# A change to a kernel

A Trainium2 kernel in Tile. Each change is traced through the code before it is run; then its result is given, and at the end why.

## The inputs

From the reference program:

~~~python
D_MODEL = 2048
BATCH = 1
SEQ = 512
DEPTH = 1
SWA_Q_HEADS = 32
SWA_KV_HEADS = 4
SWA_HEAD_DIM = 64
SWA_WINDOW = 128
SWA_BLOCK = 128
ROPE_THETA = 500000.0
ROPE_DIM = SWA_HEAD_DIM // 4
DN_K_HEADS = 16
DN_V_HEADS = 32
DN_HEAD_K = 128
DN_HEAD_V = 128
DN_CONV = 4
DN_CHUNK = 64
EPS = 1e-6
SWA_Q = SWA_Q_HEADS * SWA_HEAD_DIM
SWA_KV = SWA_KV_HEADS * SWA_HEAD_DIM
DN_KEY = DN_K_HEADS * DN_HEAD_K
DN_VAL = DN_V_HEADS * DN_HEAD_V
DN_CONV_CH = 2 * DN_KEY + DN_VAL
IN_SIZES = (SWA_Q, SWA_KV, SWA_KV, SWA_Q, DN_CONV_CH, DN_VAL, DN_V_HEADS, DN_V_HEADS, D_MODEL, D_MODEL)
IN_WIDTH = sum(IN_SIZES)
kernel_name = "hybrid_swa_sink_gated_deltanet_adaln"
_drawn_inputs = setup_inputs
def setup_inputs(seed: int = 0) -> dict:
    key = jax.random.key(seed)
    ks = jax.random.split(key, 20)
    D = D_MODEL
    nrm = jax.random.normal
    x = nrm(ks[0], (BATCH, SEQ, D), jnp.float32)
    c = nrm(ks[1], (BATCH, D), jnp.float32)
    offs = jax.random.randint(ks[2], (BATCH, 1), 0, 4096, dtype=jnp.int32)
    positions = (jnp.arange(SEQ, dtype=jnp.int32)[None, :] + offs).astype(jnp.int32)
    w_ada = nrm(ks[3], (DEPTH, D, 3 * D), jnp.float32) * (0.5 * D ** -0.5)
    b_ada = nrm(ks[4], (DEPTH, 3 * D), jnp.float32) * 0.01
    norm_w = 1.0 + 0.02 * nrm(ks[5], (DEPTH, D), jnp.float32)
    w_in = nrm(ks[6], (DEPTH, D, IN_WIDTH), jnp.float32) * (D ** -0.5)
    q_norm_w = 1.0 + 0.02 * nrm(ks[7], (DEPTH, SWA_HEAD_DIM), jnp.float32)
    k_norm_w = 1.0 + 0.02 * nrm(ks[8], (DEPTH, SWA_HEAD_DIM), jnp.float32)
    sinks = nrm(ks[9], (DEPTH, SWA_Q_HEADS), jnp.float32)
    conv_w = nrm(ks[10], (DEPTH, DN_CONV, DN_CONV_CH), jnp.float32) * 0.5
    a_log = jnp.log(jax.random.uniform(ks[11], (DEPTH, DN_V_HEADS), jnp.float32, 1.0, 16.0))
    dt = jnp.exp(jax.random.uniform(ks[12], (DEPTH, DN_V_HEADS), jnp.float32,
                                    float(np.log(1e-3)), float(np.log(1e-1))))
    dt_bias = dt + jnp.log(-jnp.expm1(-dt))
    dn_norm_w = 1.0 + 0.02 * nrm(ks[13], (DEPTH, DN_HEAD_V), jnp.float32)
    w_o_swa = nrm(ks[14], (DEPTH, SWA_Q, D), jnp.float32) * (SWA_Q ** -0.5)
    w_o_dn = nrm(ks[15], (DEPTH, DN_VAL, D), jnp.float32) * (DN_VAL ** -0.5)
    w_out = nrm(ks[16], (DEPTH, D, D), jnp.float32) * (D ** -0.5)
    return {"x": x, "c": c, "positions": positions, "w_ada": w_ada, "b_ada": b_ada,
            "norm_w": norm_w, "w_in": w_in, "q_norm_w": q_norm_w, "k_norm_w": k_norm_w,
            "sinks": sinks, "conv_w": conv_w, "a_log": a_log, "dt_bias": dt_bias,
            "dn_norm_w": dn_norm_w, "w_o_swa": w_o_swa, "w_o_dn": w_o_dn, "w_out": w_out}
def setup_inputs(seed=0):
    import zlib
    import numpy as np
    out = dict(_drawn_inputs(seed))
    spreads = {}
    factors = {'b_ada': 8.0,
     'norm_w': 8.0,
     'q_norm_w': 8.0,
     'k_norm_w': 8.0,
     'sinks': 8.0,
     'a_log': 2.78,
     'dn_norm_w': 8.0}
    for name, (base, spread) in spreads.items():
        noise = np.random.default_rng([zlib.crc32(name.encode()), seed]).standard_normal(out[name].shape)
        drawn = base * np.exp(spread * noise) if base else spread * noise
        out[name] = __import__('jax').numpy.asarray(drawn.astype(out[name].dtype))
    for name, factor in factors.items():
        out[name] = (out[name] * factor).astype(out[name].dtype)
    return out
~~~

## The kernel

This version passes the check below. Parts that the changes do not touch are left out, as marked.

~~~python
import math
from contextlib import ExitStack
import concourse.bass as bass
import concourse.tile as tile
from concourse import mybir
F32 = mybir.dt.float32
F32R = mybir.dt.float32r
I32 = mybir.dt.int32
AF = mybir.ActivationFunctionType
ALU = mybir.AluOpType
AX = mybir.AxisListType
PSUM = bass.MemoryType.PSUM
DRAM = bass.MemoryType.DRAM
P = 128
T = 512
D = 2048
KT = D // P
NTB = T // P
EPS = 1e-6
KH = 16
VH = 32
QH = 32
HD = 64
# ... lines 24 to 28 left out
NST = 3
STW = 4 * 320 + NST * 4 * P
class Layer:
# ... lines 32 to 38 left out
    def dump(self, name, ap):
        if name in self.dbg:
            self.nc.sync.dma_start(out=self.dbg[name], in_=ap)
    def split(self, hi, lo, src):
        self.nc.scalar.copy(out=hi, in_=src)
        self.nc.vector.tensor_tensor(out=lo, in0=src, in1=hi.bitcast(F32), op=ALU.subtract)
    def rsqrt(self, pool, x, n, tag):
# ... lines 46 to 50 left out
        for _ in range(3):
            nc.vector.scalar_tensor_tensor(out=t, in0=y, scalar=-0.5, in1=y, op0=ALU.mult, op1=ALU.mult)
# ... lines 53 to 74 stand in the diff
    def mm3(self, ps, w, x, first, last):
        nc = self.nc
        (wh, wl), (xh, xl) = w, x
# ... lines 78 to 93 stand in the diff
    def build(self):
        tc, nc, a = self.tc, self.nc, self.a
        with ExitStack() as es:
            self.const = es.enter_context(tc.tile_pool(name="const", bufs=1))
            self.dram = es.enter_context(tc.tile_pool(name="scratch", bufs=1, space=DRAM))
            self.dnc_es = ExitStack()
            self.dnc = self.dnc_es.enter_context(tc.tile_pool(name="dnc", bufs=1, side="right"))
            self.consts()
            self.hpool = es.enter_context(tc.tile_pool(name="h", bufs=1))
            hh = self.hh = self.hpool.tile([P, KT, T], F32R, name="hh")
            hl = self.hl = self.hpool.tile([P, KT, T], F32R, name="hl")
            with ExitStack() as st:
                self.startup(st)
            if self.stop == "startup":
# ... lines 108 to 132 stand in the diff
            self.attention()
# ... lines 134 to 136 left out
    def consts(self):
        nc, a, const = self.nc, self.a, self.const
        def load(name, shape, src, dt=F32):
# ... lines 140 to 152 left out
        self.dnwh = const.tile([P, 1], F32, name="dnwh")
        nc.vector.tensor_scalar(out=self.dnwh, in0=self.dnw, scalar1=0.5, scalar2=None, op0=ALU.mult)
        self.vtok_a = const.tile([P, NTB, 256], F32, name="vtok_a")
    def startup(self, st):
        tc, nc, a, const = self.tc, self.nc, self.a, self.const
        sp = st.enter_context(tc.tile_pool(name="st1", bufs=1))
        pa = st.enter_context(tc.tile_pool(name="st_acc", bufs=1, space=PSUM))
        pt = st.enter_context(tc.tile_pool(name="st_t", bufs=1, space=PSUM))
# ... lines 161 to 163 left out
        s2 = xs.enter_context(tc.tile_pool(name="stx", bufs=2))
        for tb in range(NTB):
            xt = s2.tile([P, D], F32, tag="xt", name="xt")
            nc.sync.dma_start(out=xt, in_=a["x"][tb * P : (tb + 1) * P, :])
            junk = s2.tile([P, D], F32, tag="junk", name="junk", bufs=1)
# ... lines 169 to 180 left out
        s2 = st.enter_context(tc.tile_pool(name="st2", bufs=2))
        ch = sp.tile([P, KT], F32, name="ch")
        nc.vector.tensor_scalar(out=ch, in0=self.cT, scalar1=0.5, scalar2=None, op0=ALU.mult)
        th = sp.tile([P, KT], F32, name="cth")
# ... lines 185 to 220 left out
            scale = sp.tile([P, 4], F32, tag="scale", name="scale", bufs=2)
# ... lines 222 to 256 left out
    def gates(self, sp, pt, bd):
        nc, a, dnc = self.nc, self.a, self.dnc
        S = [P, NTB, VH]
# ... lines 260 to 290 left out
        pg = pt.tile([P, 4, P], F32, tag="misc", name="pg")
# ... lines 292 to 297 left out
        self.kd = dnc.tile(S, F32, name="kd")
# ... lines 299 to 310 left out
        for src, dst in ((G, self.g_rows), (EG, self.eg_rows), (beta, self.b_rows)):
# ... lines 312 to 319 left out
    def conv(self, pool, ps, t, y):
        nc = self.nc
        w = self.convh[:, t, :]
        nc.scalar.activation(y, ps, AF.Copy, scale=w[:, 3:4])
# ... lines 324 to 327 left out
        th = pool.tile([P, T], F32, tag="th", name="th")
        nc.scalar.activation(th, y, AF.Tanh)
        nc.vector.scalar_tensor_tensor(out=y, in0=th, scalar=1.0, in1=y, op0=ALU.add, op1=ALU.mult)
    def deltanet(self):
        tc, nc, a = self.tc, self.nc, self.a
        dram = self.dram
        self.lt_d = dram.tile([2, 2, 16, 4, HD, HD], F32, name="lt_d")
        self.lab_d = dram.tile([VH, HD, 4, HD], F32, name="lab_d")
# ... lines 336 to 338 left out
        self.k_d = dram.tile([KH, P, T], F32, name="k_d")
        self.o_d = dram.tile([VH, P, T], F32, name="o_d")
        with ExitStack() as ps:
            self.pmm = ps.enter_context(tc.tile_pool(name="pmm", bufs=2, space=PSUM))
# ... lines 343 to 384 stand in the diff
        ss = wk.tile([P, NTB], F32, tag="ss", name="ss")
        nc.vector.tensor_scalar(out=ss, in0=pss, scalar1=EPS, scalar2=None, op0=ALU.add)
# ... lines 387 to 418 stand in the diff
        nc.gpsimd.affine_select(
# ... lines 420 to 427 stand in the diff
            s = slice(k2 * HD, (k2 + 1) * HD)
            nc.sync.dma_start(
                out=A[s].rearrange("u j i -> u (j i)"), in_=self.lt_d[b, k2].rearrange("h c j i -> (h c) (j i)")
            )
            nc.sync.dma_start(
                out=bet[s],
                in_=self.b_rows.rearrange("h (c k i) -> k (h c) i", c=4, k=2)[k2, b * HD : (b + 1) * HD, :],
            )
        nb = wk.tile([P, HD], F32, tag="nbet", name="nbet", bufs=1)
# ... lines 437 to 443 stand in the diff
            t = tmp[:, : m * n].rearrange("p (j i) -> p j i", j=m)
            eng.tensor_tensor(
                out=t,
                in0=A[:, m : m + 1, m + 1 :].to_broadcast([P, m, n]),
                in1=A[:, :m, m : m + 1].to_broadcast([P, m, n]),
# ... lines 449 to 455 stand in the diff
            eng.tensor_copy(out=t, in_=A[:HD, :, q * 16 : (q + 1) * 16].rearrange("u j i -> u i j"))
# ... lines 457 to 486 stand in the diff
        nc.sync.dma_start(out=kT, in_=self.kT_d[g])
        sq = wk.tile([P, T], F32, tag="th", name="sq")
        nc.scalar.activation(sq, q, AF.Square)
        pss = self.psm.tile([P, NTB], F32, tag="ss", name="pss")
        for c in range(NTB):
# ... lines 492 to 510 stand in the diff
            qd.append(qe)
            b, hl = h // 16, h % 16
            t = self.tt[h % 4]
            for k2 in range(2):
                s = slice(k2 * HD, (k2 + 1) * HD)
                nc.sync.dma_start(out=t[s, :, s], in_=self.ts_d[b, k2, hl].rearrange("c j i -> j c i"))
# ... lines 517 to 528 stand in the diff
                nc.tensor.matmul(pu[0:HD, e, c, :], lhsT=Y[HD:P, e, c, :], rhs=TT[e][HD:P, c, HD:P], start=True, stop=True)
        for e in range(2):
            nc.vector.tensor_tensor(
                out=TT[e][0:HD, :, HD:P],
                in0=pu[0:HD, e],
# ... lines 534 to 539 stand in the diff
        for c in range(NTB):
            if c:
                pp = self.psc.tile([P, 2, P], F32, tag="sc", name="pp")
                nc.tensor.matmul(pp, lhsT=kT[:, sl(c)], rhs=S, start=True, stop=True)
                r = wk.tile([P, 2, P], F32, tag="r", name="r", bufs=1)
                for e in range(2):
                    nc.vector.scalar_tensor_tensor(
# ... lines 547 to 562 stand in the diff
                    nc.vector.tensor_scalar(
# ... lines 564 to 569 stand in the diff
                if c == 0:
                    nc.vector.tensor_copy(out=Sn, in_=pd)
                else:
                    for e in range(2):
                        nc.vector.scalar_tensor_tensor(
                            out=Sn[:, e, :], in0=S[:, e, :], scalar=self.egl[:, c, 2 * g + e : 2 * g + e + 1],
# ... lines 576 to 594 stand in the diff
                out=ms[:, e, :], in0=osq[:, e, :], scalar=1.0 / P, in1=epsq, op0=ALU.mult, op1=ALU.add
            )
# ... lines 597 to 602 stand in the diff
            nc.vector.tensor_tensor(out=z[e], in0=pt, in1=z[e], op=ALU.mult)
# ... lines 604 to 615 stand in the diff
                for kt in range(KT):
                    raw = wk.tile([P, T], F32, tag="oraw", name="oraw")
# ... lines 618 to 636 stand in the diff
        posi = wk.tile([P, T], I32, tag="r0", name="posi", bufs=1)
        nc.sync.dma_start(out=posi, in_=a["positions"].partition_broadcast(P))
        fr = keep.tile([P, 1], F32, name="freq")
# ... lines 640 to 662 left out
    def rope(self, wk, x):
# ... lines 664 to 669 left out
# ... lines 670 to 685 stand in the diff
            nc.sync.dma_start(out=blk, in_=a["k_blk"])
            mask = keep.tile([P, 2 * P], F32, name="mask")
            nc.sync.dma_start(out=mask, in_=a["k_mask"])
            sink = keep.tile([P, QH], F32, name="sink")
            nc.sync.dma_start(out=sink, in_=a["sinks"].partition_broadcast(P))
            qw = keep.tile([P, 1], F32, name="qw")
            nc.sync.dma_start(out=qw, in_=a["qnw"])
# ... lines 693 to 705 stand in the diff
                    nc.tensor.matmul(pss, lhsT=blk, rhs=sq, start=True, stop=True)
                    ms = rwk.tile([P, T], F32, tag="kms", name="kms")
                    nc.vector.tensor_scalar(out=ms, in0=pss, scalar1=1.0 / HD, scalar2=EPS, op0=ALU.mult, op1=ALU.add)
                    rk = self.rsqrt(rwk, ms, T, "ark")
                    k = rwk.tile([P, T], F32, tag="ak", name="ak")
                    nc.vector.scalar_tensor_tensor(out=k, in0=ps, scalar=kw, in1=rk, op0=ALU.mult, op1=ALU.mult)
                    self.rope(rwk, k)
                    for e in range(2):
                        d = keep.tile([P, T], F32, name=f"kd{2 * t + e}")
# ... lines 715 to 737 stand in the diff
            for tb in range(NTB):
                nc.tensor.matmul(
                    pss[:, tb, 2 * p : 2 * p + 2], lhsT=sq[:, tb * P : (tb + 1) * P], rhs=blk[:, 0 : HD + 1 : HD],
# ... lines 741 to 743 left out
            qs.append(q)
        ss = wk.tile([P, NTB * 8], F32, tag="ss", name="ss")
        nc.vector.tensor_scalar(
# ... lines 747 to 759 stand in the diff
            isl = slice(i * P, (i + 1) * P)
            r = rs[:, i, :]
            mx = wk.tile([P, 8], F32, tag="mx", name="mx")
            sm = {}
            for pp in range(2):
                for e in range(2):
                    b = slice(e * HD, (e + 1) * HD)
                    ps = self.psS.tile([P, 2, 2 * P], F32, tag="S", name="S")
                    t = wk.tile([P, 2, 2 * P], F32, tag="sm", name="sm", bufs=5)
                    for j in range(2):
# ... lines 770 to 773 left out
                        sm[2 * (2 * pp + j) + e] = t[:, j, :]
                    nc.vector.tensor_tensor(
                        out=t[:, :, k0:], in0=ps[:, :, k0:], in1=mask[:, k0:].unsqueeze(1).to_broadcast([P, 2, nk]),
                        op=ALU.add,
# ... lines 778 to 783 stand in the diff
            es = wk.tile([P, 8], F32, tag="es", name="es")
            nc.vector.tensor_tensor(out=es, in0=sk, in1=mx, op=ALU.subtract)
            nc.scalar.activation(es, es, AF.Exp)
            nc.vector.tensor_scalar(out=mx, in0=mx, scalar1=-1.0, scalar2=None, op0=ALU.mult)
            den = wk.tile([P, 8], F32, tag="den", name="den")
            for h in range(8):
                t = sm[h][:, k0:]
                nc.scalar.activation(
                    t, t, AF.Exp, scale=r[:, h : h + 1], bias=mx[:, h : h + 1], accum_out=den[:, h : h + 1]
                )
            nc.vector.tensor_tensor(out=den, in0=den, in1=es, op=ALU.add)
            nc.vector.reciprocal(out=den, in_=den)
# ... lines 796 to 801 stand in the diff
                for kb in kbs:
# ... lines 803 to 805 left out
                    if kb:
# ... lines 807 to 834 stand in the diff
            for cg in range(4):
# ... lines 836 to 842 stand in the diff
                        kt = 4 * u + kk
                        for tb in range(NTB):
                            tsl = slice(tb * P, (tb + 1) * P)
                            self.mm3(pss[tb], (yh[:, kt, tsl], yl[:, kt, tsl]), (hi[:, s], lo[:, s]), kt == 0, kt == KT - 1)
                for tb in range(NTB):
# ... lines 848 to 850 left out
# ... lines 851 to 876 stand in the diff
# ... lines 877 to 912 left out
    half = 8
# ... lines 914 to 925 left out
    blk = (n[:, None] // HD == n[None, :] // HD).astype(np.float32)
# ... lines 927 to 950 left out
~~~

## The check

Each version is built for the chip and then run in the instruction-level simulator with its race detector on. The run must end, and the outputs must be finite and agree with the reference within bounds. A version can fail by a data race, a semaphore race, a deadlock, NaN or inf, wrong values, a read of memory that it has not written, or a refusal by the build. The simulator fills memory that was never written with NaN and refuses most reads of bytes that still belong to an earlier tile. Tile gives a tile its slot at its first write; tiles of one tag take their slots in the order in which the code first writes them, while other ready work may be reordered; a deadlock over slots is found when the kernel is built.

## Change 1, to the kernel above

~~~diff
--- before.py
+++ after.py
@@ -53,22 +53,67 @@
             nc.vector.tensor_tensor(out=t, in0=t, in1=x, op=ALU.mult)
             nc.vector.scalar_tensor_tensor(out=y, in0=t, scalar=1.5, in1=y, op0=ALU.add, op1=ALU.mult)
         return y
+    def beside(self, gen, rate=1.0, queue="dn"):
+        self.side.setdefault(queue, []).append([gen, rate, 0.0])
+    def pump(self):
+        for q in self.side.values():
+            if not q:
+                continue
+            q[0][2] += q[0][1]
+            while q and q[0][2] >= 1.0:
+                q[0][2] -= 1.0
+                if next(q[0][0], True):
+                    q.pop(0)
+    def drain(self, queue):
+        for gen, _, _ in self.side.get(queue, []):
+            for _ in gen:
+                pass
+        self.side[queue] = []
+    def plan(self):
+        a, jobs = self.a, []
+        wi = lambda name, t: jobs.append((name, a["w_ch"][t]))
+        for g in range(NST, KH):
+            wi(f"k{g}", 16 + g)
+        for j in range(KT):
+            wi(f"mb{j}", 96 + j)
+        for g in range(KH):
+            wi(f"q{g}", g)
+            for e in (2 * g, 2 * g + 1):
+                wi(f"v{e}", 32 + e)
+            for e in (2 * g, 2 * g + 1):
+                wi(f"z{e}", 64 + e)
+        ma = lambda r: [wi(f"ma{j}", 146 + j) for j in r]
+        ma(range(0, 3))
+        for half in range(2):
+            jobs += [(f"od{half}_{j}", a["w_od"][half, j]) for j in range(KT)]
+            ma(range(3 + 2 * half, 5 + 2 * half))
+        for t in range(2):
+            wi(f"ak{t}", 128 + t)
+        for n in range(4):
+            for j in range(4):
+                wi(f"aq{4 * n + j}", 112 + 4 * n + j)
+            for j in range(4):
+                wi(f"ag{4 * n + j}", 130 + 4 * n + j)
+        ma(range(7, 16))
+        jobs += [(f"os{j}", a["w_os"][j]) for j in range(KT)]
+        jobs += [(f"out{c}_{u}", a["w_out"][c, u]) for c in range(4) for u in range(4)]
+        self.jobs, self.ready, self.fetched, self.used = jobs, [], 0, 0
     def fetch(self, upto):
         nc = self.nc
         while self.fetched < min(upto, len(self.jobs)):
-            src, n = self.jobs[self.fetched]
-            raw = self.wraw.tile([P, n], F32, tag="raw", name="raw")
+            src = self.jobs[self.fetched][1]
+            raw = self.wraw.tile([P, 2048], F32, tag="raw", name="raw")
             nc.sync.dma_start(out=raw, in_=src)
             parts = []
-            for o in range(0, n, 1024):
-                w = min(1024, n - o)
-                hi = self.whl.tile([P, w], F32R, tag="whi", name="whi")
-                lo = self.whl.tile([P, w], F32R, tag="wlo", name="wlo")
-                self.split(hi, lo, raw[:, o : o + w])
+            for o in range(0, 2048, 1024):
+                hi = self.whl.tile([P, 1024], F32R, tag="whi", name="whi")
+                lo = self.whl.tile([P, 1024], F32R, tag="wlo", name="wlo")
+                self.split(hi, lo, raw[:, o : o + 1024])
                 parts.append((hi, lo))
             self.ready.append(parts)
             self.fetched += 1
-    def weights(self):
+    def weights(self, name):
+        assert self.jobs[self.used][0] == name, (self.jobs[self.used][0], name)
         self.fetch(self.used + 2)
         self.used += 1
         return self.ready.pop(0)
@@ -78,16 +123,22 @@
         nc.tensor.matmul(ps, lhsT=wh, rhs=xh, start=first, stop=False)
         nc.tensor.matmul(ps, lhsT=wh, rhs=xl, start=False, stop=False)
         nc.tensor.matmul(ps, lhsT=wl, rhs=xh, start=False, stop=last)
-    def channel_tile(self, xh, xl, n=1, k0=0):
+    def channel_tile(self, name, xh=None, xl=None):
+        xh, xl = (self.hh, self.hl) if xh is None else (xh, xl)
         ps = self.pmm.tile([P, T], F32, tag="mm", name="mm")
-        for u in range(n):
-            parts = self.weights()
-            for kt in range(16):
-                hi, lo = parts[kt // 8]
-                s = slice((kt % 8) * P, (kt % 8) * P + P)
-                k = k0 + u * 16 + kt
-                self.mm3(ps, (hi[:, s], lo[:, s]), (xh[:, k, :], xl[:, k, :]), u == 0 and kt == 0, u == n - 1 and kt == 15)
+        parts = self.weights(name)
+        for kt in range(KT):
+            hi, lo = parts[kt // 8]
+            s = slice((kt % 8) * P, (kt % 8) * P + P)
+            self.mm3(ps, (hi[:, s], lo[:, s]), (xh[:, kt, :], xl[:, kt, :]), kt == 0, kt == KT - 1)
+            if kt % 2:
+                self.pump()
         return ps
+    def merge_gate(self, name, j, dst):
+        ps = self.channel_tile(f"{name}{j}")
+        th = self.gwk.tile([P, T], F32, tag="mth", name="mth")
+        self.nc.scalar.activation(th, ps, AF.Tanh, scale=0.5)
+        self.nc.sync.dma_start(out=dst[j], in_=th)
     def transpose4(self, dst, src_cols):
         for c in range(4):
             self.nc.tensor.transpose(dst[:, c * P : (c + 1) * P], src_cols(c), self.ident)
@@ -108,25 +159,19 @@
                 return
             self.wraw = es.enter_context(tc.tile_pool(name="wraw", bufs=2))
             self.whl = es.enter_context(tc.tile_pool(name="whl", bufs=3))
-            self.jobs, self.ready, self.fetched, self.used = [], [], 0, 0
-            wi = a["w_ch"]
-            self.jobs += [(wi[16 + g], 2048) for g in range(NST, KH)]
-            for g in range(KH):
-                self.jobs += [(wi[g], 2048), (wi[32 + 2 * g], 2048), (wi[33 + 2 * g], 2048), (wi[64 + 2 * g], 2048), (wi[65 + 2 * g], 2048)]
-            self.jobs += [(a["w_od"][0, j], 2048) for j in range(KT)]
-            for j in range(KT):
-                self.jobs += [(a["w_od"][1, j], 2048), (wi[96 + j], 2048)]
-            self.jobs += [(wi[128 + j], 2048) for j in range(2)]
-            for n in range(4):
-                self.jobs += [(wi[112 + 4 * n + j], 2048) for j in range(4)]
-                self.jobs += [(wi[130 + 4 * n + j], 2048) for j in range(4)]
-            self.jobs += [(wi[146 + j], 2048) for j in range(KT)]
-            self.jobs += [(a["w_os"][j], 2048) for j in range(KT)]
-            self.jobs += [(a["w_out"][c, u], 2048) for c in range(4) for u in range(4)]
+            self.gwk = es.enter_context(tc.tile_pool(name="gwk", bufs=1))
+            self.ma_d = self.dram.tile([KT, P, T], F32, name="ma_d")
+            self.mb_d = self.dram.tile([KT, P, T], F32, name="mb_d")
+            self.ao_d = self.dram.tile([KT, P, T], F32, name="ao_d")
+            self.yb_d = self.dram.tile([KT, P, T], F32, name="yb_d")
+            self.side = {}
+            self.plan()
             self.deltanet()
             self.dnc_es.close()
             if self.stop == "deltanet":
                 return
+            gp = es.enter_context(tc.tile_pool(name="gp", bufs=1, reuse_waits="tile"))
+            self.gate_bc = gp.tile([P, D], F32, name="gate_bc")
             self.branch_b()
             if self.stop == "branch_b":
                 return
@@ -343,42 +388,51 @@
             self.ptp = ps.enter_context(tc.tile_pool(name="ptp", bufs=2, space=PSUM))
             self.psm = ps.enter_context(tc.tile_pool(name="psm", bufs=1, space=PSUM))
             self.psc = ps.enter_context(tc.tile_pool(name="psc", bufs=3, space=PSUM))
-            solve = None
+            sol = ps.enter_context(tc.tile_pool(name="sol", bufs=1, side="right"))
             with ExitStack() as sa:
                 wk = sa.enter_context(tc.tile_pool(name="dnA", bufs=2))
                 for g in range(KH):
                     if g < NST:
                         y = self.kst[g]
                     else:
-                        ps_k = self.channel_tile(self.hh, self.hl)
-                        y = wk.tile([P, T], F32, tag="y", name="y")
+                        ps_k = self.channel_tile(f"k{g}")
+                        y = wk.tile([P, T], F32, tag="y", name="y", bufs=3)
                         self.conv(wk, ps_k, 16 + g, y)
-                    self.keys(wk, g, y)
-                    if g == 8:
-                        solve = self.solve(wk, 0, nc.vector)
-                    if solve:
-                        self.step(solve, 16)
-                self.step(solve, 1000)
+                    self.beside(self.keys(wk, g, y))
+                    if g == 7:
+                        self.beside(self.solve(sol, 0), 0.4, "solve")
+                for j in range(2):
+                    self.merge_gate("mb", j, self.mb_d)
+                self.drain("dn")
+            self.beside(self.solve(sol, 1), 0.4, "solve")
+            for q in self.side["solve"]:
+                q[1] = 0.6
             with ExitStack() as sb:
-                wk = sb.enter_context(tc.tile_pool(name="dnB", bufs=2))
+                wk = sb.enter_context(tc.tile_pool(name="dnB", bufs=2, reuse_waits="tile"))
                 self.tt = []
                 for n in range(4):
                     t = wk.tile([P, NTB, P], F32, tag=f"tt{n}", name=f"tt{n}", bufs=1)
                     nc.gpsimd.memset(t[HD:P, :, 0:HD], 0.0)
                     self.tt.append(t)
-                solve = self.solve(wk, 1, nc.gpsimd)
+                for j in range(2, KT):
+                    self.merge_gate("mb", j, self.mb_d)
+                for q in self.side["solve"]:
+                    q[1] = 0.25
                 for g in range(KH):
-                    self.step(solve, 10 if g < 7 else 1000)
+                    if g == 7:
+                        self.drain("solve")
                     self.heads(wk, g)
+                for j in range(3):
+                    self.merge_gate("ma", j, self.ma_d)
+                self.drain("dn")
         self.dump("o", self.o_d)
-    def step(self, gen, n):
-        for _ in range(n):
-            if next(gen, True):
-                return
     def keys(self, wk, g, y):
         nc = self.nc
         sq = wk.tile([P, T], F32, tag="sq", name="sq")
         nc.scalar.activation(sq, y, AF.Square)
+        E = [self.decay(wk, 2 * g + e) for e in range(2)]
+        yield
+        yield
         pss = self.psm.tile([P, NTB], F32, tag="ss", name="pss")
         for c in range(NTB):
             nc.tensor.matmul(pss[:, c : c + 1], lhsT=sq[:, c * P : (c + 1) * P], rhs=self.ones[:, 0:1], start=True, stop=True)
@@ -387,32 +441,36 @@
         rk = self.rsqrt(wk, ss, NTB, "rk")
         pt = self.ptp.tile([P, T], F32, tag="tp", name="ptk")
         self.transpose4(pt, lambda c: y[:, c * P : (c + 1) * P])
+        yield
         k = wk.tile([P, NTB, P], F32, tag="k", name="k")
         nc.vector.tensor_tensor(
             out=k, in0=pt.rearrange("p (c d) -> p c d", c=4), in1=rk.unsqueeze(2).to_broadcast([P, NTB, P]), op=ALU.mult
         )
         nc.sync.dma_start(out=self.k_d[g], in_=k.rearrange("p c d -> p (c d)"))
+        yield
+        yield
         pt = self.ptp.tile([P, T], F32, tag="tp", name="ptkT")
         self.transpose4(pt, lambda c: k[:, c, :])
         kT = wk.tile([P, T], F32, tag="kT", name="kT")
         nc.scalar.copy(out=kT, in_=pt)
         nc.sync.dma_start(out=self.kT_d[g], in_=kT)
+        yield
+        yield
         pk = self.ptp.tile([P, NTB, P], F32, tag="tp", name="pkk")
         for c in range(NTB):
             sl = slice(c * P, (c + 1) * P)
             nc.tensor.matmul(pk[:, c, :], lhsT=kT[:, sl], rhs=kT[:, sl], start=True, stop=True)
         for e in range(2):
             h = 2 * g + e
-            E = wk.tile([P, NTB, P], F32, tag="E", name="E", bufs=3)
-            self.decay(wk, h, E)
-            nc.vector.tensor_tensor(out=E, in0=pk, in1=E, op=ALU.mult)
+            nc.vector.tensor_tensor(out=E[e], in0=pk, in1=E[e], op=ALU.mult)
             b, hl = h // 16, h % 16
             for k2 in range(2):
                 s = slice(k2 * HD, (k2 + 1) * HD)
-                nc.sync.dma_start(out=self.lt_d[b, k2, hl].rearrange("c j i -> j c i"), in_=E[s, :, s])
-            nc.sync.dma_start(out=self.lab_d[h], in_=E[0:HD, :, HD:P])
-    def decay(self, wk, h, E):
-        nc = self.nc
+                nc.sync.dma_start(out=self.lt_d[b, k2, hl].rearrange("c j i -> j c i"), in_=E[e][s, :, s])
+            nc.sync.dma_start(out=self.lab_d[h], in_=E[e][0:HD, :, HD:P])
+    def decay(self, wk, h):
+        nc = self.nc
+        E = wk.tile([P, NTB, P], F32, tag="E", name="E", bufs=4)
         nc.sync.dma_start(out=E.rearrange("p c i -> p (c i)"), in_=self.g_rows[h].partition_broadcast(P))
         ng = self.neg_g[:, :, h].unsqueeze(2).to_broadcast([P, NTB, P])
         nc.gpsimd.tensor_tensor(out=E, in0=E, in1=ng, op=ALU.add)
@@ -420,8 +478,10 @@
             out=E, in_=E, pattern=[[0, NTB], [1, P]], compare_op=ALU.is_ge, fill=NEG, base=0, channel_multiplier=-1
         )
         nc.scalar.activation(E, E, AF.Exp)
-    def solve(self, wk, b, eng):
-        nc = self.nc
+        return E
+    def solve(self, wk, b):
+        nc = self.nc
+        eng = nc.vector
         A = wk.tile([P, HD, HD], F32, tag="A", name="A", bufs=1)
         bet = wk.tile([P, HD], F32, tag="bet", name="bet", bufs=1)
         for k2 in range(2):
@@ -437,7 +497,7 @@
         eng.tensor_scalar(out=nb, in0=bet, scalar1=-1.0, scalar2=None, op0=ALU.mult)
         eng.tensor_tensor(out=A, in0=A, in1=nb.unsqueeze(1).to_broadcast([P, HD, HD]), op=ALU.mult)
         eng.memset(A.rearrange("u j i -> u (j i)")[:, 0 : HD * HD : HD + 1], 1.0)
-        yield False
+        yield
         for m in range(1, HD - 1):
             n = HD - 1 - m
             tmp = wk.tile([P, 1024], F32, tag="atmp", name="atmp", bufs=1)
@@ -449,7 +509,7 @@
                 op=ALU.mult,
             )
             eng.tensor_tensor(out=A[:, :m, m + 1 :], in0=A[:, :m, m + 1 :], in1=t, op=ALU.add)
-            yield False
+            yield
         for q in range(4):
             tmp = wk.tile([P, 1024], F32, tag="atmp", name="atmp", bufs=1)
             t = tmp.rearrange("p (i j) -> p i j", j=HD)[:HD]
@@ -457,30 +517,48 @@
             nc.sync.dma_start(
                 out=self.ta_d[b].rearrange("h c i j -> (h c) (i j)")[:, q * 1024 : (q + 1) * 1024], in_=tmp[:HD]
             )
-            yield False
+            yield
         eng.tensor_tensor(out=A, in0=A, in1=bet.unsqueeze(2).to_broadcast([P, HD, HD]), op=ALU.mult)
         for k2 in range(2):
             s = slice(k2 * HD, (k2 + 1) * HD)
             nc.sync.dma_start(
                 out=self.ts_d[b, k2].rearrange("h c j i -> (h c) (j i)"), in_=A[s].rearrange("u j i -> u (j i)")
             )
-        yield False
+        yield
     def heads(self, wk, g):
         nc = self.nc
         sl = lambda c: slice(c * P, (c + 1) * P)
-        psq = self.channel_tile(self.hh, self.hl)
+        psq = self.channel_tile(f"q{g}")
         q = wk.tile([P, T], F32, tag="y", name="yq", bufs=3)
         self.conv(wk, psq, g, q)
-        v = []
+        ys, z = [], []
         for e in range(2):
-            psv = self.channel_tile(self.hh, self.hl)
+            psv = self.channel_tile(f"v{2 * g + e}")
             y = wk.tile([P, T], F32, tag="y", name="yv", bufs=3)
             self.conv(wk, psv, 32 + 2 * g + e, y)
+            ys.append(y)
+        self.beside(self.scan(wk, g, q, ys, z))
+        for e in range(2):
+            psz = self.channel_tile(f"z{2 * g + e}")
+            zh = wk.tile([P, T], F32, tag="z", name="zh", bufs=2)
+            nc.scalar.activation(zh, psz, AF.Copy, scale=self.dnwh)
+            th = wk.tile([P, T], F32, tag="th", name="zth")
+            nc.scalar.activation(th, psz, AF.Tanh, scale=0.5)
+            nc.vector.scalar_tensor_tensor(out=zh, in0=th, scalar=1.0, in1=zh, op0=ALU.add, op1=ALU.mult)
+            z.append(zh)
+    def scan(self, wk, g, q, ys, z):
+        nc = self.nc
+        sl = lambda c: slice(c * P, (c + 1) * P)
+        M = [self.decay(wk, 2 * g + e) for e in range(2)]
+        yield
+        v = []
+        for e, y in enumerate(ys):
             pt = self.ptp.tile([P, T], F32, tag="tp", name="ptv")
             self.transpose4(pt, lambda c: y[:, sl(c)])
             vt = wk.tile([P, NTB, P], F32, tag="vt", name="vt", bufs=3)
             nc.scalar.copy(out=vt.rearrange("p c d -> p (c d)"), in_=pt)
             v.append(vt)
+            yield
         k = wk.tile([P, NTB, P], F32, tag="k", name="k")
         nc.sync.dma_start(out=k.rearrange("p c d -> p (c d)"), in_=self.k_d[g])
         kT = wk.tile([P, T], F32, tag="kT", name="kT")
@@ -492,19 +570,17 @@
             nc.tensor.matmul(pss[:, c : c + 1], lhsT=sq[:, sl(c)], rhs=self.ones[:, 0:1], start=True, stop=True)
         epsq = wk.tile([P, NTB], F32, tag="epsq", name="epsq")
         nc.vector.tensor_scalar(out=epsq, in0=pss, scalar1=EPS, scalar2=EPS * P, op0=ALU.add, op1=ALU.mult)
+        yield
         pqk = self.ptp.tile([P, NTB, P], F32, tag="tp", name="pqk")
         for c in range(NTB):
             nc.tensor.matmul(pqk[:, c, :], lhsT=kT[:, sl(c)], rhs=q[:, sl(c)], start=True, stop=True)
-        M, qd, TT = [], [], []
+        qd, TT = [], []
         ta = wk.tile([P, 2, NTB, HD], F32, tag="ta", name="ta", bufs=1)
         lab = wk.tile([P, 2, NTB, HD], F32, tag="lab", name="lab", bufs=1)
         for e in range(2):
             h = 2 * g + e
-            E = wk.tile([P, NTB, P], F32, tag="E", name="E", bufs=3)
-            self.decay(wk, h, E)
-            nc.vector.tensor_tensor(out=E, in0=pqk, in1=E, op=ALU.mult)
-            M.append(E)
-            qe = wk.tile([P, NTB, P], F32, tag="qe", name="qe", bufs=3)
+            nc.vector.tensor_tensor(out=M[e], in0=pqk, in1=M[e], op=ALU.mult)
+            qe = wk.tile([P, NTB, P], F32, tag="qe", name="qe", bufs=2)
             qf = qe.rearrange("p c i -> p (c i)")
             nc.sync.dma_start(out=qf, in_=self.eg_rows[h].partition_broadcast(P))
             nc.gpsimd.tensor_tensor(out=qf, in0=qf, in1=q, op=ALU.mult)
@@ -517,12 +593,15 @@
             nc.sync.dma_start(out=ta[0:HD, e], in_=self.ta_d[b, hl].rearrange("c i j -> i c j"))
             nc.sync.dma_start(out=lab[0:HD, e], in_=self.lab_d[h])
             TT.append(t)
+        yield
+        yield
         py = self.ptp.tile([P, 2, NTB, HD], F32, tag="tp", name="py")
         for e in range(2):
             for c in range(NTB):
                 nc.tensor.matmul(py[HD:P, e, c, :], lhsT=lab[0:HD, e, c, :], rhs=ta[0:HD, e, c, :], start=True, stop=True)
         Y = wk.tile([P, 2, NTB, HD], F32, tag="Y", name="Y", bufs=1)
         nc.vector.tensor_copy(out=Y[HD:P], in_=py[HD:P])
+        yield
         pu = self.ptp.tile([P, 2, NTB, HD], F32, tag="tp", name="pu")
         for e in range(2):
             for c in range(NTB):
@@ -534,6 +613,7 @@
                 in1=self.neg_beta[0:HD, :, 2 * g + e].unsqueeze(2).to_broadcast([HD, NTB, HD]),
                 op=ALU.mult,
             )
+        yield
         osb = wk.tile([P, 2, NTB, P], F32, tag="osb", name="osb", bufs=1)
         osq = wk.tile([P, 2, NTB], F32, tag="osq", name="osq")
         S = None
@@ -547,16 +627,22 @@
                         out=r[:, e, :], in0=pp[:, e, :], scalar=self.neg_eg[:, c, 2 * g + e : 2 * g + e + 1],
                         in1=v[e][:, c, :], op0=ALU.mult, op1=ALU.add,
                     )
+                yield
             pv = self.psc.tile([P, 2, P], F32, tag="sc", name="pv")
             for e in range(2):
                 nc.tensor.matmul(pv[:, e, :], lhsT=TT[e][:, c, :], rhs=r[:, e, :] if c else v[e][:, c, :], start=True, stop=True)
             vn = wk.tile([P, 2, P], F32, tag="vn", name="vn", bufs=2)
             nc.scalar.copy(out=vn, in_=pv)
+            yield
             po = self.psc.tile([P, 2, P], F32, tag="sc", name="po")
             for e in range(2):
                 if c:
                     nc.tensor.matmul(po[:, e, :], lhsT=qd[e][:, c, :], rhs=S[:, e, :], start=True, stop=False)
                 nc.tensor.matmul(po[:, e, :], lhsT=M[e][:, c, :], rhs=vn[:, e, :], start=c == 0, stop=True)
+            nc.scalar.copy(out=osb[:, :, c, :], in_=po)
+            for e in range(2):
+                junk = wk.tile([P, P], F32, tag="junk", name="junk", bufs=1)
+                nc.scalar.activation(junk, po[:, e, :], AF.Square, accum_out=osq[:, e, c : c + 1])
             if c < NTB - 1:
                 vs = wk.tile([P, 2, P], F32, tag="vs", name="vs", bufs=1)
                 for e in range(2):
@@ -564,6 +650,7 @@
                         out=vs[:, e, :], in0=vn[:, e, :], scalar1=self.kd[:, c, 2 * g + e : 2 * g + e + 1],
                         scalar2=None, op0=ALU.mult,
                     )
+                yield
                 pd = self.psc.tile([P, 2, P], F32, tag="sc", name="pd")
                 nc.tensor.matmul(pd, lhsT=k[:, c, :], rhs=vs, start=True, stop=True)
                 Sn = wk.tile([P, 2, P], F32, tag="S", name="S", bufs=2)
@@ -576,19 +663,10 @@
                             in1=pd[:, e, :], op0=ALU.mult, op1=ALU.add,
                         )
                 S = Sn
-            nc.scalar.copy(out=osb[:, :, c, :], in_=po)
-            for e in range(2):
-                junk = wk.tile([P, P], F32, tag="junk", name="junk", bufs=1)
-                nc.scalar.activation(junk, po[:, e, :], AF.Square, accum_out=osq[:, e, c : c + 1])
-        z = []
-        for e in range(2):
-            psz = self.channel_tile(self.hh, self.hl)
-            zh = wk.tile([P, T], F32, tag="z", name="zh", bufs=3)
-            nc.scalar.activation(zh, psz, AF.Copy, scale=self.dnwh)
-            th = wk.tile([P, T], F32, tag="th", name="zth")
-            nc.scalar.activation(th, psz, AF.Tanh, scale=0.5)
-            nc.vector.scalar_tensor_tensor(out=zh, in0=th, scalar=1.0, in1=zh, op0=ALU.add, op1=ALU.mult)
-            z.append(zh)
+                yield
+        yield
+        while len(z) < 2:
+            yield
         ms = wk.tile([P, 2, NTB], F32, tag="ms", name="ms")
         for e in range(2):
             nc.vector.scalar_tensor_tensor(
@@ -597,6 +675,9 @@
         ro = self.rsqrt(wk, ms.rearrange("p e c -> p (e c)"), 2 * NTB, "ro")
         of = osb.rearrange("p e c d -> p (e c) d")
         nc.gpsimd.tensor_tensor(out=of, in0=of, in1=ro.unsqueeze(2).to_broadcast([P, 2 * NTB, P]), op=ALU.mult)
+        yield
+        yield
+        yield
         for e in range(2):
             pt = self.ptp.tile([P, T], F32, tag="tp", name="pto")
             self.transpose4(pt, lambda c: osb[:, e, c, :])
@@ -604,12 +685,12 @@
             nc.sync.dma_start(out=self.o_d[2 * g + e], in_=z[e])
     def branch_b(self):
         tc, nc, a = self.tc, self.nc, self.a
-        self.yb_d = self.dram.tile([KT, P, T], F32, name="yb_d")
         with ExitStack() as es:
             self.pmm = es.enter_context(tc.tile_pool(name="pmmb", bufs=4, space=PSUM))
             pg = es.enter_context(tc.tile_pool(name="pgate", bufs=1, space=PSUM))
-            wk = es.enter_context(tc.tile_pool(name="bwk", bufs=2))
-            op = es.enter_context(tc.tile_pool(name="bo", bufs=1))
+            op = es.enter_context(tc.tile_pool(name="bo", bufs=1, reuse_waits="tile"))
+            wk = es.enter_context(tc.tile_pool(name="bwk", bufs=2, reuse_waits="tile"))
+            self.beside(self.gate(wk, pg), 0.2, "gate")
             oh = op.tile([P, KT, T], F32R, name="oh")
             ol = op.tile([P, KT, T], F32R, name="ol")
             for half in range(2):
@@ -618,19 +699,20 @@
                     nc.sync.dma_start(out=raw, in_=self.o_d[half * KT + kt])
                     self.split(oh[:, kt, :], ol[:, kt, :], raw)
                 for j in range(KT):
-                    ps = self.channel_tile(oh, ol)
+                    ps = self.channel_tile(f"od{half}_{j}", oh, ol)
                     y = wk.tile([P, T], F32, tag="yb", name="yb", bufs=3)
                     if half == 0:
                         nc.scalar.copy(out=y, in_=ps)
-                        nc.sync.dma_start(out=self.yb_d[j], in_=y)
-                        continue
-                    nc.sync.dma_start(out=y, in_=self.yb_d[j])
-                    nc.vector.tensor_tensor(out=y, in0=ps, in1=y, op=ALU.add)
-                    pm = self.channel_tile(self.hh, self.hl)
-                    th = wk.tile([P, T], F32, tag="bth", name="bth", bufs=1)
-                    nc.scalar.activation(th, pm, AF.Tanh, scale=0.5)
-                    nc.vector.scalar_tensor_tensor(out=y, in0=th, scalar=1.0, in1=y, op0=ALU.add, op1=ALU.mult)
+                    else:
+                        nc.sync.dma_start(out=y, in_=self.yb_d[j])
+                        th = wk.tile([P, T], F32, tag="bth", name="bth")
+                        nc.sync.dma_start(out=th, in_=self.mb_d[j])
+                        nc.vector.tensor_tensor(out=y, in0=ps, in1=y, op=ALU.add)
+                        nc.vector.scalar_tensor_tensor(out=y, in0=th, scalar=1.0, in1=y, op0=ALU.add, op1=ALU.mult)
                     nc.sync.dma_start(out=self.yb_d[j], in_=y)
+                for j in range(2):
+                    self.merge_gate("ma", 3 + 2 * half + j, self.ma_d)
+            self.drain("gate")
         self.dump("yb", self.yb_d)
     def rope_tables(self, wk, keep):
         nc, a = self.nc, self.a
@@ -670,16 +752,13 @@
         nc.vector.tensor_tensor(out=x, in0=x, in1=t, op=ALU.add)
     def attention(self):
         tc, nc, a = self.tc, self.nc, self.a
-        self.ma_d = self.dram.tile([KT, P, T], F32, name="ma_d")
         with ExitStack() as es:
             self.pmm = es.enter_context(tc.tile_pool(name="pmma", bufs=2, space=PSUM))
             self.ptp = es.enter_context(tc.tile_pool(name="ptpa", bufs=2, space=PSUM))
             self.psS = es.enter_context(tc.tile_pool(name="pS", bufs=2, space=PSUM))
             self.psm = es.enter_context(tc.tile_pool(name="psma", bufs=1, space=PSUM))
             self.psO = es.enter_context(tc.tile_pool(name="pO", bufs=1, space=PSUM))
-            keep = es.enter_context(tc.tile_pool(name="akeep", bufs=1))
-            wk = es.enter_context(tc.tile_pool(name="awk", bufs=2))
-            ao = keep.tile([P, KT, T], F32, name="ao")
+            keep = es.enter_context(tc.tile_pool(name="akeep", bufs=1, reuse_waits="tile"))
             rot = self.rot = keep.tile([P, P], F32, name="rot")
             nc.sync.dma_start(out=rot, in_=a["k_rot"])
             blk = keep.tile([P, P], F32, name="blk")
@@ -693,13 +772,13 @@
             kw = keep.tile([P, 1], F32, name="kw")
             nc.sync.dma_start(out=kw, in_=a["knw"])
             with ExitStack() as er:
-                rwk = er.enter_context(tc.tile_pool(name="rwk", bufs=1))
+                rwk = er.enter_context(tc.tile_pool(name="rwk", bufs=1, reuse_waits="tile"))
                 self.rope_tables(rwk, keep)
             kd = []
             with ExitStack() as er:
-                rwk = er.enter_context(tc.tile_pool(name="kwk", bufs=1))
+                rwk = er.enter_context(tc.tile_pool(name="kwk", bufs=1, reuse_waits="tile"))
                 for t in range(2):
-                    ps = self.channel_tile(self.hh, self.hl)
+                    ps = self.channel_tile(f"ak{t}")
                     sq = rwk.tile([P, T], F32, tag="sq", name="ksq")
                     nc.scalar.activation(sq, ps, AF.Square)
                     pss = self.ptp.tile([P, T], F32, tag="tp", name="kss")
@@ -715,23 +794,24 @@
                         for b in range(2):
                             nc.sync.dma_start(out=d[b * HD : (b + 1) * HD], in_=k[e * HD : (e + 1) * HD])
                         kd.append(d)
+            wk = es.enter_context(tc.tile_pool(name="awk", bufs=2, reuse_waits="tile"))
             for n in range(4):
-                self.group(wk, ao, kd[n], n, blk, mask, sink, qw)
-            for j in range(KT):
-                ps = self.channel_tile(self.hh, self.hl)
-                th = wk.tile([P, T], F32, tag="th", name="mth", bufs=1)
-                nc.scalar.activation(th, ps, AF.Tanh, scale=0.5)
-                nc.sync.dma_start(out=self.ma_d[j], in_=th)
-            self.dump("ao", ao)
+                self.group(wk, kd[n], n, blk, mask, sink, qw)
+            for j in range(7, KT):
+                self.merge_gate("ma", j, self.ma_d)
+            self.drain("dn")
+            self.dump("ao", self.ao_d)
             for kt in range(KT):
-                self.split(self.hh[:, kt, :], self.hl[:, kt, :], ao[:, kt, :])
-    def group(self, wk, ao, kd, n, blk, mask, sink, qw):
+                raw = wk.tile([P, T], F32, tag="q", name="aoraw", bufs=9)
+                nc.sync.dma_start(out=raw, in_=self.ao_d[kt])
+                self.split(self.hh[:, kt, :], self.hl[:, kt, :], raw)
+    def group(self, wk, kd, n, blk, mask, sink, qw):
         nc = self.nc
         qs = []
         pss = self.psm.tile([P, NTB, 8], F32, tag="ss", name="qss")
         for p in range(4):
-            ps = self.channel_tile(self.hh, self.hl)
-            q = wk.tile([P, T], F32, tag="q", name="aq", bufs=5)
+            ps = self.channel_tile(f"aq{4 * n + p}")
+            q = wk.tile([P, T], F32, tag="q", name="aq", bufs=9)
             nc.scalar.activation(q, ps, AF.Copy, scale=qw)
             sq = wk.tile([P, T], F32, tag="rt", name="qsq", bufs=1)
             nc.scalar.activation(sq, ps, AF.Square)
@@ -747,13 +827,17 @@
             out=ss, in0=pss.rearrange("p t h -> p (t h)"), scalar1=HD * EPS, scalar2=None, op0=ALU.add
         )
         rs = self.rsqrt(wk, ss, NTB * 8, "rq").rearrange("p (t h) -> p t h", h=8)
-        sg = wk.tile([P, 4, T], F32, tag="sg", name="sg", bufs=1)
+        sg = wk.tile([P, 4, T], F32, tag="sg", name="sg", bufs=2)
         for p in range(4):
-            ps = self.channel_tile(self.hh, self.hl)
+            ps = self.channel_tile(f"ag{4 * n + p}")
             th = wk.tile([P, T], F32, tag="th", name="gth", bufs=1)
             nc.scalar.activation(sg[:, p, :], ps, AF.Copy, scale=0.5)
             nc.scalar.activation(th, ps, AF.Tanh, scale=0.5)
             nc.vector.scalar_tensor_tensor(out=sg[:, p, :], in0=th, scalar=1.0, in1=sg[:, p, :], op0=ALU.add, op1=ALU.mult)
+        self.beside(self.attend(wk, kd, n, mask, sink, qs, rs, sg))
+    def attend(self, wk, kd, n, mask, sink, qs, rs, sg):
+        nc = self.nc
+        ao = wk.tile([P, 4, T], F32, tag="ao", name="ao")
         for i in range(NTB):
             k0 = 0 if i else P
             nk = 2 * P - k0
@@ -778,6 +862,7 @@
                     )
                     c = 4 * pp + e
                     nc.vector.tensor_reduce(out=mx[:, c : c + 3 : 2], in_=t[:, :, k0:], axis=AX.X, op=ALU.max)
+                    yield
             sk = sink[:, 8 * n : 8 * n + 8]
             nc.vector.tensor_tensor(out=mx, in0=mx, in1=r, op=ALU.mult)
             nc.vector.tensor_tensor(out=mx, in0=mx, in1=sk, op=ALU.max)
@@ -796,6 +881,8 @@
             for h in range(8):
                 t = sm[h][:, k0:]
                 nc.gpsimd.tensor_scalar(out=t, in0=t, scalar1=den[:, h : h + 1], scalar2=None, op0=ALU.mult)
+            for _ in range(5):
+                yield
             po = self.psO.tile([P, 4, P], F32, tag="O", name="O")
             kbs = [0, 1] if i else [1]
             for e in range(2):
@@ -807,28 +894,31 @@
                         nc.scalar.copy(out=pT, in_=pt)
                     else:
                         nc.vector.tensor_copy(out=pT, in_=pt)
+                    yield
                     nc.tensor.matmul(
                         po[e * HD : (e + 1) * HD].rearrange("d p t -> d (p t)"),
                         lhsT=self.vtok_a[:, i - 1 + kb, n * HD : (n + 1) * HD], rhs=pT,
                         start=kb == kbs[0], stop=kb == kbs[-1],
                     )
-            nc.vector.tensor_tensor(out=ao[:, 4 * n : 4 * n + 4, isl], in0=po, in1=sg[:, :, isl], op=ALU.mult)
+            nc.vector.tensor_tensor(out=ao[:, :, isl], in0=po, in1=sg[:, :, isl], op=ALU.mult)
+        for p in range(4):
+            nc.sync.dma_start(out=self.ao_d[4 * n + p], in_=ao[:, p, :])
     def finish(self):
         tc, nc, a = self.tc, self.nc, self.a
         with ExitStack() as es:
             self.pmm = es.enter_context(tc.tile_pool(name="pmmf", bufs=2, space=PSUM))
             pf = es.enter_context(tc.tile_pool(name="pfo", bufs=1, space=PSUM))
-            yp = es.enter_context(tc.tile_pool(name="fy", bufs=1))
-            wk = es.enter_context(tc.tile_pool(name="fwk", bufs=2))
+            yp = es.enter_context(tc.tile_pool(name="fy", bufs=1, reuse_waits="tile"))
+            wk = es.enter_context(tc.tile_pool(name="fwk", bufs=2, reuse_waits="tile"))
             yh = yp.tile([P, KT, T], F32R, name="yh")
             yl = yp.tile([P, KT, T], F32R, name="yl")
-            gate = self.gate(wk, yp, pf)
+            gate = self.gate_bc
             for j in range(KT):
                 m = wk.tile([P, T], F32, tag="m", name="m")
                 nc.sync.dma_start(out=m, in_=self.ma_d[j])
                 yb = wk.tile([P, T], F32, tag="yb", name="yb")
                 nc.sync.dma_start(out=yb, in_=self.yb_d[j])
-                ps = self.channel_tile(self.hh, self.hl)
+                ps = self.channel_tile(f"os{j}")
                 nc.vector.scalar_tensor_tensor(out=m, in0=m, scalar=1.0, in1=ps, op0=ALU.add, op1=ALU.mult)
                 nc.vector.tensor_tensor(out=m, in0=m, in1=yb, op=ALU.add)
                 self.split(yh[:, j, :], yl[:, j, :], m)
@@ -836,7 +926,7 @@
                 csl = slice(cg * T, (cg + 1) * T)
                 pss = [pf.tile([P, T], F32, tag=f"o{tb}", name=f"po{tb}") for tb in range(NTB)]
                 for u in range(4):
-                    parts = self.weights()
+                    parts = self.weights(f"out{cg}_{u}")
                     for kk in range(4):
                         hi, lo = parts[kk // 2]
                         s = slice((kk % 2) * T, (kk % 2) * T + T)
@@ -851,26 +941,29 @@
                     nc.vector.tensor_tensor(out=o, in0=pss[tb], in1=gate[:, csl], op=ALU.mult)
                     nc.gpsimd.tensor_tensor(out=o, in0=o, in1=x, op=ALU.add)
                     nc.sync.dma_start(out=self.out[tb * P : (tb + 1) * P, csl], in_=o)
-    def gate(self, wk, keep, pp):
+    def gate(self, wk, pp):
         nc, a = self.nc, self.a
-        acc = keep.tile([P, D], F32, name="gacc")
+        acc = self.gate_bc
         for kt in range(KT):
             w = wk.tile([P, D], F32, tag="gw", name="gw", bufs=1)
             nc.sync.dma_start(out=w, in_=a["w_ada_gate"][kt])
+            yield
             s = self.sc[:, kt : kt + 1]
             if kt == 0:
                 nc.vector.tensor_scalar(out=acc, in0=w, scalar1=s, scalar2=None, op0=ALU.mult)
             else:
                 nc.vector.scalar_tensor_tensor(out=acc, in0=w, scalar=s, in1=acc, op0=ALU.mult, op1=ALU.add)
+            yield
         b = wk.tile([P, D], F32, tag="gw", name="gb", bufs=1)
         nc.sync.dma_start(out=b, in_=a["b_gate"].partition_broadcast(P))
+        yield
         for c in range(4):
             sl = slice(c * T, (c + 1) * T)
-            ps = pp.tile([P, T], F32, tag=f"o{c}", name="pgate")
+            ps = pp.tile([P, T], F32, tag="g", name="pgate")
             nc.tensor.matmul(ps, lhsT=self.ones, rhs=acc[:, sl], start=True, stop=True)
             nc.vector.tensor_tensor(out=acc[:, sl], in0=ps, in1=b[:, sl], op=ALU.add)
+            yield
         nc.vector.tensor_scalar(out=acc, in0=acc, scalar1=0.5, scalar2=None, op0=ALU.mult)
-        return acc
 def layout(i):
     import numpy as np
     f = lambda x: np.ascontiguousarray(x)
~~~

### Trace

1. Hunks, in order.
 - `beside/pump/drain/plan`, `fetch`, `weights(name)`: Python-side queues of generators, a named job list, raw tiles fixed at 2048 columns.
 - `channel_tile`: one job per tile, `pump()` on odd `kt`. `merge_gate`: new tag `mth` in `gwk`, writes `ma_d` or `mb_d`.
 - `build`: DRAM tiles `ma_d, mb_d, ao_d, yb_d`; pool `gp` with `gate_bc`.
 - `deltanet`: pool `sol`; keys, solve and scans queued instead of called; `y` bufs=3.
 - `keys`, `decay`, `solve`: yields; E bufs=4; solve always on the vector engine.
 - `heads`/`scan`: split; `z` and `qe` at bufs=2; the osb copy is moved up.
 - `branch_b`: gate queued at 0.2, `mb_d` read back, four `ma` tiles.
 - `attention`, `group`, `attend`: `ao` staged through `ao_d`; `q` bufs=9, `sg` bufs=2.
 - `finish`, `gate`: gate taken from `gate_bc`, PSUM tag `g`.

2. Job order against call order. The calls are k3..k15, mb0, mb1, mb2..mb15, then q, v, v, z, z per g, and ma0..2. `plan` lists k, all mb, the g groups, and `ma(range(0, 3))`. After that come od0_0..15, ma3, ma4, od1_*, ma5, ma6, ak, aq/ag, ma7..15, os, out. `branch_b` uses `3 + 2 * half + j` and attention uses `range(7, KT)`. Every assert holds. Each job is 2048 wide, as the old list also said.

3. Pump rate. `if kt % 2: self.pump()` with KT=16 gives 8 pumps per channel tile. A "dn" entry has rate 1.0, so it gets one `next` per pump. When an entry ends, `q.pop(0)` drops it and the following entry starts at credit 0.0, so nothing carries over.

4. Length of `keys`. The yields are 2 after the decay, 1 after the first transposes, 2 after the `k_d` store, and 2 after the `kT_d` store, so 7. The eighth `next` runs the pkk matmuls and both stores, `self.lt_d[b, k2, hl]` and `self.lab_d[h]`, then ends. One `keys` therefore takes exactly 8 pumps, or one channel tile, and its `lt_d` stores are emitted on the last of these.

5. First trips. NST=3, so g=0,1,2 take `self.kst[g]`, run no channel tile and only queue. At g=3 the tile k3 pumps 8 times and completes keys(0); then keys(3) is queued. k4 completes keys(1), k5 keys(2), k6 keys(3), k7 keys(4). The backlog stays at three. Does `y` with bufs=3 survive this? The conv for y6 runs after tile k6, whose pumps already emitted all of keys(3), the last reader of y3. The next write of that slot follows its readers, so this closes.

6. Trip g=7. After k7, keys(0..4) are finished. `self.beside(self.keys(wk, g, y))` makes the dn queue [keys5, keys6, keys7]. Then `self.beside(self.solve(sol, 0), 0.4, "solve")` adds the solver to a different queue. Does anything hold the solver until keys(5..7) have been emitted?
 `pump` loops over `self.side.values()` and advances each queue independently. No condition ties "solve" to "dn", and `drain("dn")` comes only after the whole g loop and two mb tiles.

7. Trip g=8, by pump of tile k8. Pumps 1 and 2 bring the solve credit to 0.4 and 0.8. Pump 3 brings it to about 1.2, so `next` runs the solver up to its first yield. At that point keys(5) has had 3 of its 8 steps; keys(6) and keys(7) have had none.
 The emitted load is `out=A[s]..., in_=self.lt_d[b, k2].rearrange("h c j i -> (h c) (j i)")` with b=0. That is all 16 values of h, each with 4 chunks: 64 partitions of 4096 elements for each k2.

8. Who wrote those bytes? With `b, hl = h // 16, h % 16`, `lt_d[0]` holds heads 0..15, which are keys 0..7, two heads each. Emitted before the load: heads 0..9 from keys(0..4). Heads 10 and 11 come at pump 8 of k8, heads 12 and 13 at the end of k9, heads 14 and 15 at the end of k10. So 6 of 16 heads are loaded before their only store appears in the program.
 No other printed line writes `lt_d`; it is allocated in `deltanet` just before this loop. The left-out lines are unchanged, and `pump` is new, so they contain no pump that would shorten the backlog.

9. Can the scheduler repair this? Dependencies follow the order in which accesses are traced. The load precedes the stores of heads 10..15, so they stand as a write after a read: the stores wait for the load. Reordering of ready work cannot place them first. The load reads DRAM scratch that was never written, on every schedule. It covers partitions hc 40..63 of each half of `A`, and the following `eng.tensor_tensor(out=A, in0=A, ...)` would process those rows.

10. The replaced version queued its solver at `g == 8`, but called `keys` directly, so all of keys 0..8 were emitted before its first step. The delay of three is new here.

11. The other solver: `solve(sol, 1)` is queued after `self.drain("dn")`, so `lt_d[1]` is complete. Does solve 0 finish before scan 0 reads `ta_d` and `ts_d`? It has 1 + 62 + 4 + 1 = 68 yields. From k8 to mb1 there are 10 tiles, 80 pumps at 0.4, about 32 steps. The 14 mb tiles give 112 pumps at 0.6, about 67 more. 99 exceeds 69, so solve 0 ends in time. `drain("solve")` at g=7 precedes the queuing of scan 8, the first user of b=1.

12. `scan`: about 25 yields against 40 pumps per g. z is filled during the following 16 pumps, and `while len(z) < 2` is reached later or idles harmlessly. `z` slots are rewritten by g+1 only after 40 pumps, past the last transpose use. In PSUM, `sc` has three slots, and the readers of each of pp, pv, po and pd are emitted before the next of them is written. These close.

13. `branch_b`: the `mb_d` tiles are all stored before phase B ends. The `gate` generator has 37 yields; 36 tiles at 0.2 give about 57 credits, so it ends before `drain("gate")`. `gate_bc` is complete before `finish`. In `attention`, `drain("dn")` precedes the loads of `ao_d`, so all 16 rows are stored. `hh` is overwritten only after ma15 has used it.

14. Ranking. The one fault found is the load of `lt_d[0]` at the third pump of tile k8, with heads 10..15 unwritten. It is certain on every schedule and comes early in the run. Its bytes are NaN filled by the simulator, so a NaN report is the neighbouring form, but the cause met first is a read of memory that was never written. The forecast is a failure by that read.

Verdict before the run: it reads memory that it has not written, or goes out of bounds (chance of passing: 4 in 100).

### Result

The version produced NaN or inf.

~~~text
NonfiniteError: lt_d_1049 has 98304 nan elements, 37.5%
~~~

## Trying a fix

Steps 7 and 8 found it: one `k2` load of `lt_d[0]` spans 16 heads, 262144 elements; heads 10 to 15 are 6 × 16384 = 98304 NaN, the 37.5% of `lt_d_1049`. The solver must be queued after keys(7) ends, at tile k10.

~~~diff
--- before.py
+++ after.py
@@ -400,5 +400,5 @@
                         self.conv(wk, ps_k, 16 + g, y)
                     self.beside(self.keys(wk, g, y))
-                    if g == 7:
+                    if g == 10:
                         self.beside(self.solve(sol, 0), 0.4, "solve")
                 for j in range(2):
~~~

Tile k10's eighth pump emits the last stores of keys(7), so the load follows all 16 heads. Solve 0 keeps 56 pumps at 0.4, about 22 steps, then 112 at 0.6, about 67: 89 against 69 needed before scan 0. The second solver is still drained at g=7, before scan 8. Slot counts stay unchanged. The risk is a later fault, in the scan, branch or attention phases, that the early NaN stop hid. Chance of passing: 80 in 100.

The patched version passed the check.

The run confirms that the load of `lt_d[0]` follows its stores; the patched version was not run on a chip. The patch cures the fault but gives up three tiles of overlap. The 10 rests on the eight steps of `keys`: another `yield` there would break it. "The solver must be queued after keys(7) ends" is too strong: only its first `next` has to follow, so a tie inside `pump` would also serve.

## Why change 1 failed

The deciding rule comes from the code and from the way in which Tile orders accesses: a load traced before a store makes the store wait for the load. What protected these lines before was the direct call of `keys`, which emitted every store of a trip before the solver could take a step.

A chip would be harmed too (not run): the same order loads whatever DRAM held, and the triangular solve goes on with it.

The trace in hindsight. The forecast was right on the cause, though not on the form of the report. Steps 6 to 8 decided it. Step 9's rows 40..63 are 24 rows of 4096 elements, which agrees with the message's count.

Step 14 is false in "a NaN report is the neighbouring form": `NonfiniteError` was the report itself, since never-written DRAM holds NaN in the simulator.

The patched version's solve 0 takes its first step in tile k11, three tiles later than before, so step 11's margin of 99 against 69 shrinks to about 89. Step 8 leans on left-out lines for other writers; the count supports it.

To carry over. When direct calls become generators served from several queues, count for each consumer how many producer steps have been emitted at the `next` that reads their output, here the solver's first; a consumer in its own queue needs an explicit tie to the last producer of what it reads, or a read that a recount proves late enough, because Tile orders accesses only as they are emitted.
